# A change to a kernel

A Trainium2 kernel in raw Bass for eight cores. Each change is traced through the code before it is run; then its result is given, and at the end why.

## The inputs

From the reference program:

~~~python
D_MODEL = 1024
BATCH = 8
SEQ = 2048
DEPTH = 4
N_MEM = 256
MLP_HIDDEN = 4 * D_MODEL
RMS_EPS = 1e-6
LN_EPS = 1e-5
MASK_VALUE = -1e30
MIN_FORGET = 1e-20
N_MIXERS = 3
LAYER_KINDS = tuple(i % N_MIXERS for i in range(DEPTH))
N_PER_KIND = tuple(LAYER_KINDS.count(k) for k in range(N_MIXERS))
HGRN_HEAD_DIM = 128
HGRN_HEADS = D_MODEL // HGRN_HEAD_DIM
HGRN_WIDTH = HGRN_HEADS * HGRN_HEAD_DIM
HGRN_CHUNK = 64
SWA_HEAD_DIM = 64
SWA_Q_HEADS = D_MODEL // SWA_HEAD_DIM
SWA_KV_HEADS = 2
SWA_GROUP = SWA_Q_HEADS // SWA_KV_HEADS
SWA_WINDOW = 128
SWA_BLOCK = SWA_WINDOW
SWA_Q_WIDTH = SWA_Q_HEADS * SWA_HEAD_DIM
SWA_KV_WIDTH = SWA_KV_HEADS * SWA_HEAD_DIM
ROPE_THETA = 10000.0
CONV_DIM = D_MODEL
CONV_WIDTH = 31
XA_HEADS = 4
XA_HEAD_DIM = 128
XA_WIDTH = XA_HEADS * XA_HEAD_DIM
A_IN = 4 * HGRN_WIDTH + XA_WIDTH
B_IN = SWA_Q_WIDTH + 2 * SWA_KV_WIDTH + XA_WIDTH
C_IN = 2 * CONV_DIM + XA_WIDTH
kernel_name = "hybrid_hgrn2_swa_conformer_trunk"
def setup_inputs(seed: int = 0) -> dict:
    key = jax.random.key(seed)
    ks = iter(jax.random.split(key, 64))
    def nrm(shape, scale):
        return scale * jax.random.normal(next(ks), shape, jnp.float32)
    def gain(shape):
        return 1.0 + 0.05 * jax.random.normal(next(ks), shape, jnp.float32)
    NA, NB, NC = N_PER_KIND
    res = 0.5
    offsets = jax.random.randint(next(ks), (BATCH, 1), 0, 4096, dtype=jnp.int32)
    positions = offsets + jnp.arange(SEQ, dtype=jnp.int32)[None, :]
    return {
        "x": nrm((BATCH, SEQ, D_MODEL), 1.0),
        "mem": nrm((BATCH, N_MEM, D_MODEL), 1.0),
        "positions": positions,
        "norm_mix_g": gain((DEPTH, D_MODEL)),
        "norm_mlp_g": gain((DEPTH, D_MODEL)),
        "mem_norm_g": gain((DEPTH, D_MODEL)),
        "xa_w_kv": nrm((DEPTH, D_MODEL, 2 * XA_WIDTH), D_MODEL ** -0.5),
        "xa_q_norm_g": gain((DEPTH, XA_HEAD_DIM)),
        "xa_k_norm_g": gain((DEPTH, XA_HEAD_DIM)),
        "mlp_w_up": nrm((DEPTH, D_MODEL, MLP_HIDDEN), D_MODEL ** -0.5),
        "mlp_w_down": nrm((DEPTH, MLP_HIDDEN, D_MODEL), res * MLP_HIDDEN ** -0.5),
        "hgrn_lb_logits": nrm((DEPTH, HGRN_WIDTH), 0.5),
        "a_w_in": nrm((NA, D_MODEL, A_IN), D_MODEL ** -0.5),
        "a_o_norm_g": gain((NA, HGRN_WIDTH)),
        "a_w_out": nrm((NA, HGRN_WIDTH + XA_WIDTH, D_MODEL), res * (HGRN_WIDTH + XA_WIDTH) ** -0.5),
        "b_w_in": nrm((NB, D_MODEL, B_IN), D_MODEL ** -0.5),
        "b_q_norm_g": gain((NB, SWA_HEAD_DIM)),
        "b_k_norm_g": gain((NB, SWA_HEAD_DIM)),
        "b_sinks": nrm((NB, SWA_Q_HEADS), 0.5),
        "b_w_out": nrm((NB, SWA_Q_WIDTH + XA_WIDTH, D_MODEL), res * (SWA_Q_WIDTH + XA_WIDTH) ** -0.5),
        "c_w_in": nrm((NC, D_MODEL, C_IN), D_MODEL ** -0.5),
        "c_conv_w": nrm((NC, CONV_WIDTH, CONV_DIM), CONV_WIDTH ** -0.5),
        "c_conv_b": nrm((NC, CONV_DIM), 0.02),
        "c_ln_g": gain((NC, CONV_DIM)),
        "c_ln_b": nrm((NC, CONV_DIM), 0.02),
        "c_w_out": nrm((NC, CONV_DIM + XA_WIDTH, D_MODEL), res * (CONV_DIM + XA_WIDTH) ** -0.5),
    }
~~~

## The kernel

This version passes the check below. Parts that the changes do not touch are left out, as marked.

~~~python
import contextlib
import math
import numpy as np
import concourse.bass as bass
import concourse.mybir as mybir
from concourse.bass_utils import run_bass_kernel_spmd
F32 = mybir.dt.float32
BF16 = mybir.dt.bfloat16
I32 = mybir.dt.int32
AF = mybir.ActivationFunctionType
ALU = mybir.AluOpType
D = 1024
# ... lines 13 to 81 left out
def pack_vecs(inp):
    vp = VecPack()
    for l in range(DEPTH):
        vp.add_feat("nmix%d" % l, inp["norm_mix_g"][l])
        vp.add_feat("nmlp%d" % l, inp["norm_mlp_g"][l])
        vp.add_feat("nmem%d" % l, inp["mem_norm_g"][l])
        vp.add_feat("xaq%d" % l, inp["xa_q_norm_g"][l])
        vp.add_feat("xak%d" % l, inp["xa_k_norm_g"][l])
        vp.add_feat("lbl%d" % l, inp["hgrn_lb_logits"][l])
    for i in range(2):
        vp.add_feat("aon%d" % i, inp["a_o_norm_g"][i])
    vp.add_feat("bq", np.tile(inp["b_q_norm_g"][0], 2))
    vp.add_feat("bk", np.tile(inp["b_k_norm_g"][0], 2))
    sk = np.asarray(inp["b_sinks"][0], np.float32)[HEAD_ORDER]
    vp.add("sink", np.tile(sk[None, :], (128, 1)))
    vp.add("cbp", np.repeat(np.asarray(inp["c_conv_b"][0], np.float32).reshape(64, 16).T, 8, axis=0))
    vp.add_feat("lng", inp["c_ln_g"][0])
    vp.add_feat("lnb", inp["c_ln_b"][0])
    return vp
# ... lines 101 to 110 left out
def layer_weights(inp, l):
# ... lines 112 to 126 left out
        win = w[:, np.concatenate(cols)]
        wo = np.asarray(inp["b_w_out"][idx])
        wout = wo[np.concatenate(hc + [np.arange(1024, 1536)])]
    else:
        w = np.asarray(inp["c_w_in"][idx])
        cols = []
        for c in range(8):
            cols.append(np.arange(c * 128, (c + 1) * 128))
            cols.append(np.arange(1024 + c * 128, 1024 + (c + 1) * 128))
        cols.append(np.arange(2048, 2560))
        win = w[:, np.concatenate(cols)]
        wout = inp["c_w_out"][idx]
    return {
        "win%d" % l: np.ascontiguousarray(win, dtype=np.float32),
        "wout%d" % l: np.ascontiguousarray(wout, dtype=np.float32),
        "wup%d" % l: np.ascontiguousarray(inp["mlp_w_up"][l], dtype=np.float32),
        "wdn%d" % l: np.ascontiguousarray(inp["mlp_w_down"][l], dtype=np.float32),
        "wkv%d" % l: np.ascontiguousarray(inp["xa_w_kv"][l], dtype=np.float32),
# ... lines 145 to 151 stand in the diff
          "lnsqD": "ln_dve", "lnmm": "ln_dve", "lnvar": "ln_dve", "lnsubD": "ln_dve", "lnmul": "ln_dve",
          "lnsqP": "ln_pool", "lnsubP": "ln_pool", "gE": "glu_act", "gL": "glu_act", "gS": "glu_act",
          "sden": "sden_dve", "srec": "sden_dve"}
class Signals:
    def __init__(self, nc, stack, known, order):
        self.order = {} if order is None else order
        self.nc = nc
        self.stack = stack
        self.known = known
        self.sem = {}
        self.total = {}
        self.value = {}
    def handle(self, name):
        name = SHARED.get(name, name)
        if name not in self.sem:
            self.sem[name] = self.stack.enter_context(self.nc.semaphore("s_" + name))
            self.total[name] = 0
        return self.sem[name]
    def up(self, name, key, by=1):
        s = self.handle(name)
        assert (name, key) not in self.value, (name, key)
        shared = SHARED.get(name, name)
        self.total[shared] += by
        self.value[name, key] = self.total[shared]
        self.order.setdefault((name, key), len(self.order))
        return s, by
    def at(self, name, key):
        return self.handle(name), 1 if self.known is None else self.known[name, key]
# ... lines 180 to 183 left out
    def wait_ge(self, sem, value):
        if sem is None or self.passed.get(sem.name, 0) >= value:
            return
        self.passed[sem.name] = value
        self.e.wait_ge(sem, value)
# ... lines 189 to 207 left out
def build_pass(vidx, nv, known, ended, order):
# ... lines 209 to 234 left out
    kxa = sbuf("kxa", [128, 4, 256], BF16)
    vxa = sbuf("vxa", [128, 2, 512], BF16)
    rmem = sbuf("rmem", [128, 256], F32)
    small = sbuf("small", [128, 112], F32)
# ... lines 239 to 241 left out
    ps = stack.enter_context(nc.psum_tensor("ps", [128, 8, 512], F32))
    sig = Signals(nc, stack, known, order)
    up, at = sig.up, sig.at
# ... lines 245 to 259 left out
    def mx(block, off, shape, dtype):
        o = (block * T * 2 + off) // 4
        assert o + words(shape, dtype) <= 12 * T // 2
        return shaped(mixw[:, o:o + words(shape, dtype)], shape, dtype)
    def V(name, j=0):
        c = vidx[name] + j
        return vec[:, c:c + 1]
# ... lines 267 to 279 left out
    def hold(b, name, key):
        before = emptied.get(b)
        emptied[b] = (name, key)
        return at(*before) if before else (None, 0)
# ... lines 284 to 329 left out
        for hp in range(4):
# ... lines 331 to 335 left out
        for _ in range(n):
# ... lines 337 to 366 left out
    def nm_bufs(w, g):
        if w == 0:
            return mx(0, 0, [8, GS], BF16), mx(4, 2048 * (g % 2), [GS], F32)
# ... lines 370 to 372 left out
    def nm_sqf(c):
        return mx(0, 2048 * c, [GS], F32)
    def nm_four(q):
        return mx(7, 2048 + 1024 * q, [GS], BF16)
    def nm_sqf_act(act, l, g, cs):
        for c in cs:
# ... lines 379 to 381 left out
            act.e.activation(nm_sqf(c), xT[:, c, gs(g)], AF.Square).then_inc(*up("nsqA", (l, 0, g, c)))
# ... lines 383 to 394 left out
    def nm_sq_act(act, l, w, g, cs=range(8)):
        sq, _ = nm_bufs(w, g)
        if nm_fours(l, w, g):
            nm_sqf_act(act, l, g, cs)
# ... lines 399 to 403 left out
        for c in cs:
            if c not in nm_pool(l, w):
                act.wait_ge(*x_ready(l, w, g, c))
                act.e.activation(sq[:, c, :], xT[:, c, gs(g)], AF.Square).then_inc(*up("nsqA", (l, w, g, c)))
    def nm_sq_pool(pool, l, w, g, cs=None):
        sq, _ = nm_bufs(w, g)
# ... lines 410 to 413 left out
        for c in cs or nm_pool(l, w):
            pool.wait_ge(*x_ready(l, w, g, c))
            pool.e.tensor_tensor(sq[:, c, :], xT[:, c, gs(g)], xT[:, c, gs(g)], ALU.mult).then_inc(
                *up("nsqP", (l, w, g, c)))
    def nm_pe(pe, l, w, g, b):
        sq, _ = nm_bufs(w, g)
        pe.wait_ge(*hold(b, "nLn", (l, w, g)))
# ... lines 421 to 424 left out
        else:
            for c in range(8):
                pe.wait_ge(*at("nsqP" if c in nm_pool(l, w) else "nsqA", (l, w, g, c)))
                ins = pe.e.matmul(ps[:, b, :], onesb, sq[:, c, :], start=c == 0, stop=c == 7)
# ... lines 429 to 432 left out
        _, rs = nm_bufs(w, g)
# ... lines 434 to 438 left out
        act.wait_ge(*at("nLn", (l, w, g)))
        act.e.activation(rs, rs, AF.Exp, scale=-0.5).then_inc(*up("nrs", (l, w, g)))
    def nm_h_dve(dve, l, w, g, cs=range(8)):
        _, rs = nm_bufs(w, g)
        dve.wait_ge(*at("nrs", (l, w, g)))
        for c in cs:
            dve.e.scalar_tensor_tensor(hT[:, c, gs(g)], xT[:, c, gs(g)], V(("nmlp%d" if w else "nmix%d") % l, c), rs,
                                       ALU.mult, ALU.mult).then_inc(*up("nh", (l, w, g, c)))
    def h_ready(l, w, g):
        return at("nh", (l, w, g, 7))
    def kv_bufs(l, hp=0):
        if l == 0:
            return (mx(5, 0, [8, 256], F32), mx(7, 0, [8, 256], BF16), mx(5, 0, [2, 256], F32), mx(5, 2048, [2, 256], BF16))
        return (sc(16384, [8, 256], F32), sc(24576, [8, 256], BF16), mx(2, 2048 * hp, [2, 256], F32),
                mx(3, 1024 * hp, [2, 256], BF16))
    def kv_load_sp(sp, l):
        mf, _, _, _ = kv_bufs(l)
# ... lines 456 to 476 stand in the diff
            ins = acc(pe, ps[:, b, hh * 256:(hh + 1) * 256],
                      [(wt[:, kc, hh * 128:(hh + 1) * 128], memn[:, kc, :]) for kc in range(8)])
        ins.then_inc(*up("pe_kvk", (l, hp)))
        wl.done(wi, "pe_kvk", (l, hp))
        kv_bank[l, hp] = (b, b2)
    kv_bank = {}
    def kv_ones_pe(pe, l, hp):
# ... lines 484 to 490 stand in the diff
        act.wait_ge(*at("pe_kvk", (l, hp)))
        act.e.activation(ksq, ps[:, kv_bank[l, hp][0], :].rearrange("p (a b) -> p a b", a=2), AF.Square).then_inc(
            *up("kvsq", (l, hp)))
    def kv_rs_act(act, l, hp):
        _, _, krs, _ = kv_bufs(l, hp)
        act.wait_ge(*at("pe_kvs", (l, hp)))
        if l == 0 and hp > 0:
            act.wait_ge(*at("kxa", (l, hp - 1)))
        act.e.activation(krs, ps[:, kv_bank[l, hp][1], :].rearrange("p (a b) -> p a b", a=2), AF.Ln, bias=CC(C_EPSR),
                         scale=1.0 / 128).then_inc(*up("kvLn", (l, hp)))
        act.wait_ge(*at("kvLn", (l, hp)))
        act.e.activation(krs, krs, AF.Exp, scale=-0.5).then_inc(*up("kvrs", (l, hp)))
    def kv_keys_dve(dve, l, hp):
        _, _, krs, _ = kv_bufs(l, hp)
        b, _ = kv_bank[l, hp]
        dve.wait_ge(*at("kvrs", (l, hp)))
# ... lines 507 to 519 stand in the diff
                      [(memn[:, kc, m * 128:(m + 1) * 128], wt[:, kc, :]) for kc in range(8)])
        ins.then_inc(*up("pe_kvv", (l, vp)))
        wl.done(wi, "pe_kvv", (l, vp))
        kv_bank[l, 2 + vp] = (b, b)
    def kv_values_act(act, l, vp):
        b, _ = kv_bank[l, 2 + vp]
# ... lines 526 to 539 stand in the diff
        act.e.activation(rmem[:], ps[:, b, 0:256], AF.Ln, bias=CC(C_EPSR), scale=1.0 / D).then_inc(*up("rmemLn", 0))
        act.wait_ge(*at("rmemLn", 0))
        act.e.activation(rmem[:], rmem[:], AF.Exp, scale=-0.5).then_inc(*up("rmem", 0))
    def xa_bufs(l, j):
        o = 24064 + 5120 * (j % 2) if KINDS[l] == 2 else 5120 * (j % 3)
        return sc(o, [GS], BF16), sc(o + 1024, [GS], F32), sc(o + 3072, [2, GS], BF16)
    def xa_banks(l, j):
        return (3, 4, 5, 4, 7) if KINDS[l] == 2 else (5 * (j % 2), 1, 2, 4, 1)
    def xa_P_pe(pe, l, j):
        g, h = divmod(j, 4)
        wi = W["xw", l][h // 2]
        b = xa_banks(l, j)[0]
        pe.wait_ge(*hold(b, "xq", (l, j)))
        pe.wait_ge(*landed(wi))
        proj(pe, b, wtile(wi), (h % 2) * 128, g).then_inc(*up("pe_xP", (l, j)))
        if g == 3 and h % 2 == 1:
            wl.done(wi, "pe_xP", (l, j))
    def xa_SS_pe(pe, l, j):
        sq, _, _ = xa_bufs(l, j)
        b = xa_banks(l, j)[1]
        pe.wait_ge(*hold(b, "xLn", (l, j)))
        pe.wait_ge(*at("xsq", (l, j)))
        acc(pe, ps[:, b, :], [(onesb, sq)]).then_inc(*up("pe_xSS", (l, j)))
    def xa_SC_pe(pe, l, j):
        g, h = divmod(j, 4)
        b = xa_banks(l, j)[2]
        pe.wait_ge(*hold(b, "xE", (l, j)))
        pe.wait_ge(*hold(b + 1, "xE", (l, j)))
        pe.wait_ge(*at("xq", (l, j)))
        if j == 0:
            pe.wait_ge(*at("kxa", (l, 1)))
        for m in range(2):
            ins = acc(pe, ps[:, b + m, :], [(kxa[:, h, m * 128:(m + 1) * 128], mt(8 + h, g))])
        ins.then_inc(*up("pe_xSC", (l, j)))
    def xa_PV_pe(pe, l, j):
        g, h = divmod(j, 4)
        _, _, ee = xa_bufs(l, j)
        _, _, _, bn, bd = xa_banks(l, j)
        pe.wait_ge(*hold(bd, "xLd", (l, j)))
# ... lines 579 to 585 stand in the diff
    def xa_sq_act(act, l, j):
        sq, _, _ = xa_bufs(l, j)
        act.wait_ge(*at("pe_xP", (l, j)))
        act.e.activation(sq, ps[:, xa_banks(l, j)[0], :], AF.Square).then_inc(*up("xsq", (l, j)))
    def xa_ln_act(act, l, j):
        _, rs, _ = xa_bufs(l, j)
        act.wait_ge(*at("pe_xSS", (l, j)))
        n = 2 if KINDS[l] == 2 else 3
        if j >= n:
            act.wait_ge(*at("xo", (l, j - n)))
        act.e.activation(rs, ps[:, xa_banks(l, j)[1], :], AF.Ln, bias=CC(C_EPSR), scale=1.0 / 128).then_inc(
            *up("xLn", (l, j)))
    def xa_ex_act(act, l, j):
        _, rs, _ = xa_bufs(l, j)
        act.wait_ge(*at("xLn", (l, j)))
        act.e.activation(rs, rs, AF.Exp, scale=-0.5).then_inc(*up("xrs", (l, j)))
    def xa_E_act(act, l, j):
        _, _, ee = xa_bufs(l, j)
# ... lines 604 to 607 left out
        _, rs, _ = xa_bufs(l, j)
# ... lines 609 to 612 left out
    def xa_q_dve(dve, l, j):
        g, h = divmod(j, 4)
        _, rs, _ = xa_bufs(l, j)
        dve.wait_ge(*at("xrs", (l, j)))
        dve.e.tensor_tensor(mt(8 + h, g), ps[:, xa_banks(l, j)[0], :], rs, ALU.mult).then_inc(*up("xq", (l, j)))
    def xa_o_dve(dve, l, j):
        g, h = divmod(j, 4)
        _, rs, _ = xa_bufs(l, j)
        dve.wait_ge(*at("xrd", (l, j)))
        dve.e.tensor_tensor(mt(8 + h, g), ps[:, xa_banks(l, j)[3], :], rs, ALU.mult).then_inc(*up("xo", (l, j)))
# ... lines 623 to 635 left out
    def opm_pe(pe, l, u, b):
        o, g = opm_unit(l, u)
        wi = W["ob", l][o // 2]
        pe.wait_ge(*hold(b, "opm", (l, u)))
# ... lines 640 to 658 left out
    def opx_pe(pe, l, g, o, b):
        wi = W["ws", l][o // 4]
        pe.wait_ge(*hold(b, "opx", (l, g, o)))
# ... lines 662 to 687 left out
    def up_pe(pe, l, hp, j, g):
        wi = W["up", l, hp][j // 2]
        b = next_bank()
        pe.wait_ge(*hold(b, "relu", (l, hp, j, g)))
# ... lines 692 to 698 left out
    def up_act(act, l, hp, j, g):
# ... lines 700 to 706 left out
        act.e.activation(hid(hp, j)[:, gs(g)], r, AF.Square).then_inc(*up("hid", (l, hp, j, g)))
    def dn_pe(pe, l, hp, o, g):
        wi = W["dn", l, hp][o // 2]
        b = next_bank()
        pe.wait_ge(*hold(b, "dnadd", (l, hp, o, g)))
# ... lines 712 to 730 left out
        for hp in range(4):
# ... lines 732 to 747 left out
        for hp in range(4):
# ... lines 749 to 767 left out
    def op_and_mlp_dve(dve, l):
# ... lines 769 to 775 left out
        for hp in range(4):
            if hp == 1 and l + 1 < DEPTH:
                kv_memn_dve(dve, l + 1)
# ... lines 779 to 816 left out
    rp_pos, rp_a1, rp_a2, rp_a3 = mx(4, 0, [GS], I32), mx(4, 2048, [GS], F32), mx(5, 0, [GS], F32), mx(5, 2048, [GS], F32)
# ... lines 818 to 823 left out
    def rope_dve(dve):
# ... lines 825 to 827 left out
        for g in range(NG):
# ... lines 829 to 831 left out
            dve.e.tensor_scalar(rp_a1, rp_a1, CC(C_INVF), None, ALU.mult).then_inc(*up("rpang", (g, 0)))
            for w in range(2):
# ... lines 834 to 836 left out
                dve.e.tensor_scalar(rp_a2, rp_a1, 1.0 / TWO_PI, MAGIC, ALU.mult, ALU.add).then_inc(*up("rpstep", (g, w, 0)))
# ... lines 838 to 842 left out
                dve.e.scalar_tensor_tensor(rp_a3, rp_a2, -C1, rp_a1, ALU.mult, ALU.add).then_inc(*up("rpstep", (g, w, 2)))
# ... lines 844 to 847 left out
                dve.e.scalar_tensor_tensor(rp_a3, rp_a2, -C2, rp_a3, ALU.mult, ALU.add).then_inc(*up("rpstep", (g, w, 3)))
# ... lines 849 to 853 left out
    def sink_act(act):
        act.e.activation(small[:, 64:80], vec[:, vidx["sink"]:vidx["sink"] + 16], AF.Exp).then_inc(*up("esink", 0))
    NU = 8 * NG
    def lb_act(act):
        e_ = small[:, 24:56].rearrange("p (l c) -> p l c", l=4)
        for ll in range(4):
            act.e.activation(e_[:, ll, :], vec[:, vidx["lbl%d" % ll]:vidx["lbl%d" % ll] + 8], AF.Exp).then_inc(*up("lbexp", ll))
    def lb_dve(dve):
        e_ = small[:, 24:56].rearrange("p (l c) -> p l c", l=4)
        tot, lb, oml = small[:, 56:64], small[:, 8:16], small[:, 16:24]
# ... lines 864 to 872 left out
        dve.e.tensor_tensor(lb, lb, tot, ALU.mult).then_inc(*up("lbs", 4))
        dve.wait_ge(*at("lbs", 4))
        dve.e.tensor_scalar(oml, lb, -1.0, 1.0, ALU.mult, ALU.add).then_inc(*up("lbs", 5))
        dve.e.tensor_scalar(small[:, 96:104], lb, -1.0, 1e-20, ALU.mult, ALU.add).then_inc(*up("lbs", 6))
    def hg_FG(k):
        return mx(8, 4096 * (k % 3), [2, GS], F32)
    def hg_LF(k):
        return mx(11, 2048 * (k % 2), [GS], F32)
# ... lines 881 to 887 left out
    def hg_H(k):
        o = 14464 + 7168 * (k % 2)
        return {"qq": sc(o, [2, GS], BF16), "r1": sc(o, [GS], F32), "kk": sc(o + 2048, [4, 256], BF16),
                "am": sc(o + 2048, [4, 128], BF16), "k2t": sc(o + 4096, [4, 128], BF16), "sq": sc(o + 4096, [GS], BF16),
# ... lines 892 to 896 left out
    BF_, BG_, BQ_, BV_, BA_, BK_, BO_, BT_ = range(8)
    def hg_pe(pe, l):
        fill = iter(range(8))
        for i in range(NU + 3):
            if i < NU:
# ... lines 902 to 904 left out
                pe.wait_ge(*hold(BF_, "hE1", (l, i)))
                if h == 0:
                    proj_behind_norm(pe, BF_, wf, 0, l, 0, g)
                else:
                    proj(pe, BF_, wf, 0, g)
                if l == 0 and i < 3:
                    nm_pe(pe, 0, 0, i + 1, BO_)
            else:
                opm_pe(pe, l, next(fill), BF_)
            if i >= 3:
                hg_o_pe(pe, l, i - 3)
            if i < NU:
                pe.wait_ge(*hold(BG_, "hsgt", (l, i)))
                proj(pe, BG_, wf, 128, g).then_inc(*up("pe_hFG", (l, i)))
                if g == 3:
                    wl.done(W["fg", l][h], "pe_hFG", (l, i))
            else:
                opm_pe(pe, l, next(fill), BG_)
            if i >= 3:
                k = i - 3
                pe.wait_ge(*hold(BQ_, "hLnS", (l, k)))
                pe.wait_ge(*at("hSQ", (l, k)))
                acc(pe, ps[:, BQ_, :], [(onesb, hg_H(k)["sq"])]).then_inc(*up("pe_hSS", (l, k)))
            if 0 <= i - 2 < NU:
# ... lines 929 to 931 left out
                pe.wait_ge(*hold(BA_, "ham", (l, k)))
# ... lines 933 to 937 left out
                pe.wait_ge(*hold(BT_, "hk2t", (l, k)))
# ... lines 939 to 942 left out
            if 0 <= i - 1 < NU:
# ... lines 944 to 947 left out
                pe.wait_ge(*hold(BV_, "hvtk", (l, k)))
# ... lines 949 to 952 left out
            if 0 <= i - 2 < NU:
                k = i - 2
                H = hg_H(k)
                pe.wait_ge(*hold(BK_, "hST", (l, k, hg_end(k))))
                pe.wait_ge(*at("hk2t", (l, k)))
                pe.wait_ge(*at("hvtk", (l, k)))
                for c in range(4):
                    ins = acc(pe, ps[:, BK_, c * 128:(c + 1) * 128], [(H["k2t"][:, c, :], H["vtk"][:, c, :])])
                ins.then_inc(*up("pe_hKV", (l, k)))
            if 0 <= i - 1 < NU:
                pe.wait_ge(*hold(BQ_, "hqe", (l, i - 1)))
                proj(pe, BQ_, wq, 0, (i - 1) % 4).then_inc(*up("pe_hQ", (l, i - 1)))
                if (i - 1) % 4 == 3:
                    wl.done(W["qv", l][(i - 1) // 4], "pe_hQ", (l, i - 1))
            elif i > NU:
                opm_pe(pe, l, next(fill), BQ_)
            if l > 0 and i == 0:
                nm_pe(pe, l, 0, 3, BO_)
                kv_keys_pe(pe, l, 0, BA_, BT_)
                kv_keys_pe(pe, l, 1, BK_, BO_)
                kv_values_pe(pe, l, 0, BV_)
                kv_values_pe(pe, l, 1, BQ_)
# ... lines 975 to 987 stand in the diff
        pe.wait_ge(*at("ham", (l, k)))
        pe.wait_ge(*at("hsbf", (l, k)))
        pe.wait_ge(*at("hqs", (l, k)))
        for c in range(4):
            ins = acc(pe, ps[:, BO_, c * 128:(c + 1) * 128],
                      [(H["vtk"][:, c, :], H["am"][:, c, :]), (H["sbf"][:, c, :], H["qq"][:, 1, c * 128:(c + 1) * 128])])
# ... lines 994 to 999 stand in the diff
                act.e.activation(hg_H(k)["sq"], ps[:, BO_, :], AF.Square).then_inc(*up("hSQ", (l, k)))
            if l == 0 and i < 3:
                nm_sq_act(act, 0, 0, i + 1)
                nm_rs_act(act, 0, 0, i + 1)
            if i < NU:
                fg = hg_FG(i)
                act.wait_ge(*at("pe_hFG", (l, i)))
                if i >= 3:
                    act.wait_ge(*at("hkk", (l, i - 3)))
                    act.wait_ge(*at("hsgt", (l, i - 3)))
                act.e.activation(fg, ps[:, BF_:BF_ + 2, :], AF.Exp, scale=-1.0).then_inc(*up("hE1", (l, i)))
                if l > 0 and i == 0:
                    nm_rs_act(act, l, 0, 3)
            if 0 <= i - 2 < NU:
                k = i - 2
                act.wait_ge(*at("pe_hT", (l, k)))
                act.e.activation(hg_H(k)["k2t"], ps[:, BT_, 0:256].bitcast(BF16).rearrange("p (a b) -> p a b", a=4),
                                 AF.Copy).then_inc(*up("hk2t", (l, k)))
            if i >= 3:
                k = i - 3
                r1 = hg_H(k)["r1"]
                act.wait_ge(*at("pe_hSS", (l, k)))
                act.e.activation(r1, ps[:, BQ_, :], AF.Ln, bias=CC(C_EPSR), scale=1.0 / 128).then_inc(*up("hLnS", (l, k)))
                act.wait_ge(*at("hLnS", (l, k)))
                act.e.activation(r1, r1, AF.Exp, scale=-0.5).then_inc(*up("hrs", (l, k)))
            if i < NU:
                act.wait_ge(*at("hE1", (l, i)))
                act.e.activation(fg, fg, AF.Ln, bias=1.0).then_inc(*up("hL1", (l, i)))
                if l > 0 and i == 0:
                    kv_sq_act(act, l, 0)
# ... lines 1030 to 1032 left out
                else:
                    act.e.activation(fg, fg, AF.Exp, scale=-1.0).then_inc(*up("hE2", (l, i)))
                    if i == 0:
                        kv_sq_act(act, l, 1)
            if 0 <= i - 1 < NU:
                k = i - 1
                ex = hg_EX(k)["all"]
                act.wait_ge(*at("hee", (l, k)))
                act.e.activation(ex, ex, AF.Exp).then_inc(*up("hEx", (l, k)))
            if i < NU:
                act.wait_ge(*at("hlf", (l, i)))
                if l == 0:
                    act.e.activation(fg[:, 0, :], fg[:, 0, :], AF.Exp, scale=-1.0).then_inc(*up("hE2", (l, i)))
                else:
                    h = i // 4
                    act.e.activation(hg_LF(i), hg_LF(i), AF.Ln, bias=small[:, 8 + h:9 + h]).then_inc(*up("hL3", (l, i)))
            if 0 <= i - 1 < NU:
                k = i - 1
                act.wait_ge(*at("pe_hV", (l, k)))
                act.e.activation(hg_H(k)["vtk"], ps[:, BV_, :].rearrange("p (a b) -> p a b", a=4), AF.Copy,
                                 scale=-1.0).then_inc(*up("hvtk", (l, k)))
            if l > 0 and i == 0:
                for n in range(2):
# ... lines 1056 to 1071 stand in the diff
            if 0 <= i - 2 < NU:
                k = i - 2
                h = k // 4
                H, X = hg_H(k), hg_EX(k)
                dve.wait_ge(*at("hEx", (l, k)))
                dve.wait_ge(*at("hE2", (l, k)))
                if k >= 2:
                    dve.wait_ge(*at("pe_hO", (l, k - 2)))
                dve.e.scalar_tensor_tensor(H["kk"].rearrange("p i (r t) -> p (i r) t", r=2)[:, :, 0:64],
                                           hg_FG(k)[:, 0, :].rearrange("p (c t) -> p c t", c=8), 1.0,
                                           X["k"].rearrange("p (c t) -> p c t", c=8),
                                           ALU.subtract, ALU.mult).then_inc(*up("hkk", (l, k)))
                dve.wait_ge(*at("pe_hQ", (l, k)))
                if k >= 2:
                    dve.wait_ge(*at("hmix", (l, k - 2)))
                if l == 0:
                    dve.e.tensor_tensor(H["qq"][:, 0, :], ps[:, BQ_, :], X["q"], ALU.mult).then_inc(*up("hqe", (l, k)))
                else:
                    dve.e.scalar_tensor_tensor(H["qq"][:, 0, :], ps[:, BQ_, :], small[:, 16 + h:17 + h], X["q"], ALU.mult,
                                               ALU.mult).then_inc(*up("hqe", (l, k)))
            if 0 <= i - 1 < NU:
                k = i - 1
                dve.wait_ge(*(at("hlf", (l, k)) if l == 0 else at("hL3", (l, k))))
# ... lines 1095 to 1100 stand in the diff
                        kv_keys_dve(dve, l, n)
            if 0 <= i - 2 < NU:
                k = i - 2
                dve.wait_ge(*at("pe_hT", (l, k)))
                dve.e.tensor_tensor(hg_H(k)["am"], ps[:, BA_, :].rearrange("p (a b) -> p a b", a=4),
                                    maskA[:, None, :].to_broadcast([128, 4, 128]), ALU.mult).then_inc(*up("ham", (l, k)))
            if 0 <= i - 2 < NU:
                k = i - 2
                g = k % 4
                r0 = (4 * k) % 8
                dve.wait_ge(*at("pe_hKV", (l, k)))
                if g == 0:
                    dve.wait_ge(*at("hS0", (l, k)))
                for c in range(hg_end(k) + 1):
                    if c > 0 or g > 0:
                        dve.wait_ge(*at("hST", (l, k, c - 1) if c > 0 else (l, k - 1, 3)))
                    if c == 0 and k >= 2:
                        dve.wait_ge(*at("hsbf", (l, k - 2)))
                    if c == 3 and k >= 1:
                        dve.wait_ge(*at("hsbf", (l, k - 1)))
                    dve.e.scalar_tensor_tensor(hg_S[:, (r0 + c + 1) % 8, :], hg_S[:, r0 + c, :], hg_EX(k)["c"][:, c, 1:2],
                                               ps[:, BK_, c * 128:(c + 1) * 128], ALU.mult, ALU.add).then_inc(
                                                   *up("hST", (l, k, c)))
            if i >= 3:
# ... lines 1125 to 1127 left out
                dve.e.tensor_tensor(r1, ps[:, BO_, :], r1, ALU.mult).then_inc(*up("hr1", (l, k)))
            if l == 0 and i < 3:
                nm_h_dve(dve, 0, 0, i + 1, range(4))
            if i < NU:
                h = i // 4
                fg, lf = hg_FG(i), hg_LF(i)
                if l == 0:
                    dve.wait_ge(*at("hL1", (l, i)))
                    dve.e.tensor_scalar(lf, fg[:, 0, :], -1.0, LN_MIN, ALU.mult, ALU.max).then_inc(*up("hlf", (l, i)))
                    dve.wait_ge(*at("hE2g", (l, i)))
                else:
                    dve.wait_ge(*at("hE2", (l, i)))
                    dve.e.scalar_tensor_tensor(lf, fg[:, 0, :], small[:, 16 + h:17 + h],
                                               small[:, 96 + h:97 + h].to_broadcast([128, GS]), ALU.mult, ALU.max).then_inc(
                                                   *up("hlf", (l, i)))
                if i >= 4:
                    dve.wait_ge(*at("hmix", (l, i - 4)))
                dve.e.scalar_tensor_tensor(hg_SG(i), ps[:, BG_, :], V("aon%d" % idx, h), fg[:, 1, :], ALU.mult,
# ... lines 1146 to 1155 stand in the diff
        for i in range(NU + 3):
            if i == 0:
                if l > 0:
                    pool.wait_ge(*at("hE1", (l, 0)))
                pool.e.memset(hg_rr[:, 0:1], 0.0).then_inc(*up("hrr0", l))
                pool.wait_ge(*at("hrr0", l))
            if l == 0 and i < 3:
                nm_sq_pool(pool, 0, 0, i + 1)
            if 2 <= i <= NU + 1:
                load_until(pool, "pe_hQ", (l, i - 2))
            if 0 <= i - 2 < NU:
                k = i - 2
                H, ee = hg_H(k), hg_EX(k)["c"]
                kk = H["kk"]
                pool.wait_ge(*at("hkk", (l, k)))
                pool.e.tensor_tensor(kk[:, :, 64:128], kk[:, :, 0:64], ee[:, :, 2:3].to_broadcast([128, 4, 64]),
                                     ALU.mult).then_inc(*up("hkk2", (l, k)))
                pool.wait_ge(*at("hqe", (l, k)))
                qe, qs = H["qq"][:, 0, :], H["qq"][:, 1, :]
                pool.e.tensor_tensor(qs.rearrange("p (i r t) -> p i r t", r=2, t=64), qe.rearrange("p (i r t) -> p i r t", r=2, t=64),
                                     ee[:, :, 0:2][:, :, :, None].to_broadcast([128, 4, 2, 64]), ALU.mult).then_inc(
                                         *up("hqs", (l, k)))
            if l > 0 and i == 1:
                load_until(pool, "pe_kvk", (l, 1))
# ... lines 1180 to 1206 left out
            if i >= 3:
# ... lines 1208 to 1213 left out
                if l == 0 and k == 20:
                    pool.wait_ge(*at("pe_kvv", (0, 1)))
                pool.e.tensor_tensor(mt(h, g), hg_H(k)["r1"], hg_SG(k), ALU.mult).then_inc(*up("hmix", (l, k)))
# ... lines 1217 to 1310 left out
    sw_vtk = mx(10, 0, [16, 2, 65], BF16)
# ... lines 1312 to 1315 left out
    def sw_A(v, m):
        a = (2 * v + m) % 4
        o = 4160 + 544 * a
        return sc((12288, 14336, 24576, 26624)[a], [2, GS], BF16), mx(10, o, [2, 128], BF16), mx(10, o + 512, [4], F32)
    def sw_dst(u):
        return mt(8, u) if u < 4 else mt((u - 4) // 4, (u - 4) % 4)
    def sw_scores_pe(pe, l, v, m):
        c, g = divmod(v - 4, 4)
        ee, _, _ = sw_A(v, m)
        b = 4 + 2 * m
        i0 = 4 * g + 2 * m
        pe.wait_ge(*hold(b, "sE", (l, v, m)))
        pe.wait_ge(*hold(b + 1, "sE", (l, v, m)))
# ... lines 1329 to 1344 left out
    def sw_out_pe(pe, l, v, m):
        c, g = divmod(v - 4, 4)
        ee, _, _ = sw_A(v, m)
        i0 = 4 * g + 2 * m
        pe.wait_ge(*hold(3, "so", (l, v, m)))
# ... lines 1350 to 1360 left out
    def sw_proj_pe(pe, l, i):
# ... lines 1362 to 1365 left out
        pe.wait_ge(*hold(i % 2, "sqn", (l, i)))
# ... lines 1367 to 1369 left out
        if i < 4:
            pe.wait_ge(*hold(3, "svtk", (l, g)))
# ... lines 1372 to 1380 left out
    def sw_pe(pe, l):
        fill = iter(range(8))
        sw_proj_pe(pe, l, 0)
        for i in range(NSU + 3):
# ... lines 1385 to 1387 left out
            if i < NSU:
                pe.wait_ge(*hold(2, "sLn", (l, i)))
# ... lines 1390 to 1399 left out
            if 0 <= i - 1 < NSU:
                b = sw_rb(i - 1)
                pe.wait_ge(*hold(b, "st2", (l, i - 1)))
# ... lines 1403 to 1408 left out
            if i < 2:
                kv_keys_pe(pe, l, i, 4 + i, 6)
            if i in (2, 3):
                kv_ones_pe(pe, l, i - 2)
            if i in (3, 4):
                kv_values_pe(pe, l, i - 3, 3)
            if 4 <= v - 1 < NSU:
                pe.wait_ge(*hold(2, "scp", (l, v - 1)))
# ... lines 1417 to 1426 left out
    def sw_act(act, l):
        for i in range(NSU + 3):
            v = i - 2
            if i < NSU:
                sq, _, rs, _ = sw_Q(i)
                act.wait_ge(*at("pe_sP", (l, i)))
                act.e.activation(sq, ps[:, i % 2, :], AF.Square).then_inc(*up("ssq", (l, i)))
# ... lines 1434 to 1452 left out
            if i in (1, 2):
                kv_sq_act(act, l, i - 1)
            if i in (3, 4):
                kv_rs_act(act, l, i - 3)
            if i in (4, 5):
                kv_values_act(act, l, i - 4)
    def sw_exp_act(act, l, v, m):
        ee, _, _ = sw_A(v, m)
# ... lines 1461 to 1463 left out
    def sw_o_dve(dve, l, v, m):
        c = (v - 4) // 4
        _, o_, dn = sw_A(v, m)
# ... lines 1467 to 1471 left out
        dve.e.tensor_tensor(d4, po[:, :, :, 64], small[:, 64 + 2 * c:66 + 2 * c][:, None, :].to_broadcast([128, 2, 2]),
# ... lines 1473 to 1478 left out
        dve.e.tensor_tensor(o_.rearrange("p b (h d) -> p b h d", h=2), po[:, :, :, 0:64],
                            d4[:, :, :, None].to_broadcast([128, 2, 2, 64]), ALU.mult).then_inc(*up("so", (l, v, m)))
    def sw_dve(dve, l):
        for i in range(NSU + 3):
# ... lines 1483 to 1485 left out
            if 0 <= i - 1 < NSU:
# ... lines 1487 to 1492 left out
                dve.e.scalar_tensor_tensor(qn, ps[:, u % 2, :], V("bk" if u < 4 else "bq"), rs, ALU.mult, ALU.mult).then_inc(
# ... lines 1494 to 1498 left out
            if 0 <= i - 1 < NSU:
# ... lines 1500 to 1503 left out
                dve.e.tensor_tensor(t2, ps[:, sw_rb(u), :], sinT[:, gs(g)], ALU.mult).then_inc(*up("st2", (l, u)))
# ... lines 1505 to 1512 left out
            if i in (3, 4):
                kv_keys_dve(dve, l, i - 3)
            for u in {NSU: (0, 1), NSU + 1: (2, 3), NSU + 2: (4, 5, 6, 7)}.get(i, ()):
                opm_dve(dve, l, u)
    def sw_pool(pool, l):
        pool.wait_ge(*at("pe_sP", (l, 0)))
        pool.e.memset(sw_vtk[:, :, :, 64:65], 1.0).then_inc(*up("svone", l))
        for i in range(NSU + 1):
            if 0 <= i - 1 < NSU:
# ... lines 1522 to 1525 left out
                pool.e.tensor_tensor(rs, qn, cosT[:, gs(u % 4)], ALU.mult).then_inc(*up("st1", (l, u)))
# ... lines 1527 to 1543 left out
    def cv_u2(c):
        return mx(5, 4160 * (c % 2), [8, UW], BF16)
    blk5 = blkm.rearrange("p (c q) -> p c q", c=16)[:, None, :, :].to_broadcast([128, NSH, 16, PH])
    def cv_pe(pe, l):
        for n in range(max(NCV, XAEND)):
            j, odd = divmod(n - XA0, 2)
            if n < 32:
# ... lines 1551 to 1555 left out
                pe.wait_ge(*hold(1, "gE", n))
# ... lines 1557 to 1561 left out
            if n < 32:
                pe.wait_ge(*hold(0, "gu", n))
# ... lines 1564 to 1567 left out
            if 0 <= m < 32:
                c, a = m // 4, 2 * (m % 4)
                pe.wait_ge(*hold(2, "cvev", (m, 1)))
# ... lines 1571 to 1581 left out
            if n == 0:
                nm_pe(pe, l, 0, 3, 7)
                kv_keys_pe(pe, l, 0, 3, 7)
                kv_keys_pe(pe, l, 1, 4, 5)
                kv_values_pe(pe, l, 0, 5)
                kv_values_pe(pe, l, 1, 6)
            if n == 1:
                for i in range(2):
                    kv_ones_pe(pe, l, i)
    def cv_act(act, l):
        for n in range(max(NCV, XAEND)):
# ... lines 1593 to 1609 left out
            if 0 <= m < 32:
# ... lines 1611 to 1616 left out
                for k in range(2):
                    act.e.activation(y2[:, (a + k) % 4, :], ps[:, 2, k * TP:(k + 1) * TP], AF.Identity,
                                     bias=V("cbp", c * 8 + a + k)).then_inc(*up("cvev", (m, k)))
# ... lines 1620 to 1623 left out
            if n == 0:
                nm_rs_act(act, l, 0, 3)
                for i in range(2):
                    kv_sq_act(act, l, i)
                for i in range(2):
                    kv_values_act(act, l, i)
            if n == 1:
                for i in range(2):
                    kv_rs_act(act, l, i)
    def cv_dve(dve, l):
        for n in range(max(NCV, XAEND)):
            j, odd = divmod(n - XA0, 2)
            m = n - LAG + 1
            if 0 <= m < 32:
# ... lines 1638 to 1641 left out
                for k in range(2):
                    kv = cv_kt(c)[:, (a + k) * KROW:(a + k + 1) * KROW].rearrange("p (d q) -> p d q", d=NSH)[:, :, None, :]
                    dve.e.tensor_tensor(cv_wm(m, k), kv.to_broadcast([128, NSH, 16, PH]), blk5, ALU.mult).then_inc(
                        *up("cvwm", (m, k)))
            if n < 32:
# ... lines 1647 to 1651 left out
                dve.e.tensor_tensor(cv_u(c)[:, :, 64 * g:64 * g + 64], ps[:, 0, :].rearrange("k (s p) -> k p s", p=PH),
                                    cv_t(n).rearrange("k (s p) -> k p s", p=PH), ALU.mult).then_inc(*up("gu", n))
# ... lines 1654 to 1659 left out
            if n == 2:
                for i in range(2):
                    kv_keys_dve(dve, l, i)
# ... lines 1663 to 1715 left out
    def ln_bufs(g):
        o = 10240 * (g % 2)
        return {"sq": [sc(o + 1024 * i, [GS], BF16) for i in (0, 1, 4, 5, 6, 7, 8, 9)], "mu": sc(o + 2048, [GS], F32),
# ... lines 1719 to 1721 left out
    def ln_pe(pe, l, g):
# ... lines 1723 to 1725 left out
        pe.wait_ge(*hold(b1, "lnmu", g))
# ... lines 1727 to 1730 left out
        pe.wait_ge(*hold(b2, "lnvar", g))
        for c in range(8):
            pe.wait_ge(*at("lnsq" + LN_ENG[c], (g, c)))
            ins = pe.e.matmul(ps[:, b2, :], onesb, L["sq"][c], start=c == 0, stop=c == 7)
        ins.then_inc(*up("pe_lnq", g))
    def ln_act(act, l, g):
        L = ln_bufs(g)
        b1, b2 = ln_bank[g]
        for c in range(8):
            if LN_ENG[c] == "A":
# ... lines 1741 to 1743 left out
                act.e.activation(L["sq"][c], mt(c, g), AF.Square).then_inc(*up("lnsqA", (g, c)))
# ... lines 1745 to 1750 left out
        for c in range(8):
            act.wait_ge(*at("lnmul", (g, c)))
            act.e.activation(mt(c, g), L["t"][c % 3], AF.Silu, bias=V("lnb", c), scale=V("lng", c)).then_inc(
                *up("cvsilu", (l, g, c)))
    def ln_dve(dve, l, g):
        L = ln_bufs(g)
        b1, b2 = ln_bank[g]
        for c in range(8):
            if LN_ENG[c] == "D":
# ... lines 1760 to 1762 left out
                dve.e.tensor_tensor(L["sq"][c], mt(c, g), mt(c, g), ALU.mult).then_inc(*up("lnsqD", (g, c)))
        dve.wait_ge(*at("lnmu", g))
        dve.wait_ge(*at("pe_lnq", g))
        dve.e.tensor_tensor(L["t"][0], L["mu"], L["mu"], ALU.mult).then_inc(*up("lnmm", g))
        dve.wait_ge(*at("lnmm", g))
        dve.e.scalar_tensor_tensor(L["t"][0], ps[:, b2, :], 1.0 / D, L["t"][0], ALU.mult, ALU.subtract).then_inc(*up("lnvar", g))
        dve.wait_ge(*at("lnrs", g))
        for c in range(8):
# ... lines 1771 to 1778 left out
            dve.e.tensor_tensor(t, t, L["rs"], ALU.mult).then_inc(*up("lnmul", (g, c)))
    def ln_pool(pool, l, g):
        L = ln_bufs(g)
        for c in range(8):
            if LN_ENG[c] == "P":
# ... lines 1784 to 1786 left out
                pool.e.tensor_tensor(L["sq"][c], mt(c, g), mt(c, g), ALU.mult).then_inc(*up("lnsqP", (g, c)))
# ... lines 1788 to 1808 left out
    with stack, nc.Block() as block:
        @block.tensor
        def _(e):
            pe = Lane(e)
            pe.wait_ge(*at("cstb", 0))
            nm_pe(pe, 0, 0, 0, BO_)
# ... lines 1815 to 1903 left out
    _, first, wl = build_pass(vidx, nv, None, None, None)
    _, second, _ = build_pass(vidx, nv, None, wl.ends, first.order)
    nc, _, _ = build_pass(vidx, nv, second.value, wl.ends, first.order)
    return nc
_CACHE = {}
def kernel(**inputs):
    inp = inputs
    vp = pack_vecs(inp)
    vecs = vp.build()
    if "nc" not in _CACHE:
        _CACHE["nc"] = build_program(vp.idx, vecs.shape[1])
# ... lines 1915 to 1932 left out
~~~

## The check

Each version is built for the chip and then run in the instruction-level simulator with its race detector on. The run must end, and the outputs must be finite and agree with the reference within bounds. A version can fail by a data race, a semaphore race, a deadlock, NaN or inf, wrong values, a read of memory that it has not written, or a refusal by the build. The simulator fills memory that was never written with NaN and refuses most reads of bytes that still belong to an earlier tile.

## Change 1, to the kernel above

~~~diff
--- before.py
+++ after.py
@@ -145,7 +145,7 @@
     }
 WIN_COLS = {0: 4608, 1: 1792, 2: 2560}
 SHARED = {"lbexp": "start_act", "esink": "start_act",
-          "memsq": "kv_act", "rmemLn": "kv_act", "rmem": "kv_act", "kvsq": "kv_act", "kvLn": "kv_act", "kvrs": "kv_act",
+          "memsq": "kv_dve", "kvraw": "kv_dve", "kvsqD": "kv_dve", "vxaD": "kv_dve", "rmemLn": "kv_act", "rmem": "kv_act", "kvsq": "kv_act", "kvLn": "kv_act", "kvrs": "kv_act",
           "hrr0": "fill_pool", "hS0": "fill_pool", "svone": "fill_pool", "u2pad": "fill_pool",
           "rpang": "rope_dve", "rpstep": "rope_dve", "rppos": "rope_dve", "rpred": "rope_dve",
           "lnsqA": "ln_act", "lnmu": "ln_act", "lnLn": "ln_act", "lnrs": "ln_act",
@@ -456,21 +456,22 @@
         if l > 0:
             sp.wait_ge(*h_ready(l - 1, 1, 3))
         sp.e.dma_start(out=mf, in_=mem_d.rearrange("k p t -> p k t")).then_inc(*up("memx", l, 16))
-    def kv_memn_dve(dve, l):
+    def kv_memn_dve(dve, l, cs=range(8)):
         mf, memn, _, _ = kv_bufs(l)
         dve.wait_ge(*at("memx", l))
         if l == 0:
             dve.wait_ge(*at("rmem", 0))
-        dve.e.tensor_scalar(small[:, 2:3], V("xak%d" % l), V("xaq%d" % l), 128.0 ** -0.5, ALU.mult, ALU.mult).then_inc(
-            *up("kgain", l))
-        for c in range(8):
+        if 0 in cs:
+            dve.e.tensor_scalar(small[:, 2:3], V("xak%d" % l), V("xaq%d" % l), 128.0 ** -0.5, ALU.mult, ALU.mult).then_inc(
+                *up("kgain", l))
+        for c in cs:
             dve.e.scalar_tensor_tensor(memn[:, c, :], mf[:, c, :], V("nmem%d" % l, c), rmem[:], ALU.mult, ALU.mult).then_inc(
                 *up("memn", (l, c)))
     def kv_keys_pe(pe, l, hp, b, b2):
         _, memn, _, ksq = kv_bufs(l, hp)
         wi = W["kv", l][hp]
         wt = wtile(wi)
-        pe.wait_ge(*hold(b, "kxa", (l, hp)))
+        pe.wait_ge(*hold(b, "kxa" if l > 0 else "kvraw", (l, hp)))
         pe.wait_ge(*at("memn", (l, 7)))
         pe.wait_ge(*landed(wi))
         for hh in range(2):
@@ -484,7 +485,7 @@
         _, _, _, ksq = kv_bufs(l, hp)
         b2 = kv_bank[l, hp][1]
         pe.wait_ge(*hold(b2, "kvLn", (l, hp)))
-        pe.wait_ge(*at("kvsq", (l, hp)))
+        pe.wait_ge(*at("kvsq" if l > 0 else "kvsqD", (l, hp)))
         acc(pe, ps[:, b2, :], [(onesb, ksq)]).then_inc(*up("pe_kvs", (l, hp)))
     def kv_sq_act(act, l, hp):
         _, _, _, ksq = kv_bufs(l, hp)
@@ -507,13 +508,16 @@
         dve.wait_ge(*at("kgain", l))
         if l > 0:
             dve.wait_ge(*at("pe_xPV", (l - 1, 15)))
-        dve.e.scalar_tensor_tensor(kxa[:, 2 * hp:2 * hp + 2, :], ps[:, b, :].rearrange("p (a b) -> p a b", a=2),
+        if l == 0:
+            dve.wait_ge(*at("kvraw", (l, hp)))
+        raw = kv_raw if l == 0 else ps[:, b, :].rearrange("p (a b) -> p a b", a=2)
+        dve.e.scalar_tensor_tensor(kxa[:, 2 * hp:2 * hp + 2, :], raw,
                                    small[:, 2:3], krs, ALU.mult, ALU.mult).then_inc(*up("kxa", (l, hp)))
     def kv_values_pe(pe, l, vp, b):
         _, memn, _, _ = kv_bufs(l)
         wi = W["kv", l][2 + vp]
         wt = wtile(wi)
-        pe.wait_ge(*hold(b, "vxa", (l, vp)))
+        pe.wait_ge(*hold(b, "vxa" if l > 0 else "vxaD", (l, vp)))
         pe.wait_ge(*landed(wi))
         for m in range(2):
             ins = acc(pe, ps[:, b, m * 256:(m + 1) * 256],
@@ -526,14 +530,34 @@
         act.wait_ge(*at("pe_kvv", (l, vp)))
         act.e.activation(vxa[:, :, vp * 256:(vp + 1) * 256], ps[:, b, :].rearrange("p (a b) -> p a b", a=2),
                          AF.Copy).then_inc(*up("vxa", (l, vp)))
-    def rmem_act_sq(act):
+    def memsq_dve(dve, p):
         mf, sq, _, _ = kv_bufs(0)
-        act.wait_ge(*at("memx", 0))
-        act.e.activation(sq, mf, AF.Square).then_inc(*up("memsq", 0))
+        dve.wait_ge(*at("memx", 0))
+        m = mf[:, 2 * p:2 * p + 2, :]
+        dve.e.tensor_tensor(sq[:, 2 * p:2 * p + 2, :], m, m, ALU.mult).then_inc(*up("memsq", p))
+    kv_raw = mx(6, 0, [2, 256], F32)
+    def kv_raw_dve(dve, hp):
+        b = kv_bank[0, hp][0]
+        dve.wait_ge(*at("pe_kvk", (0, hp)))
+        dve.wait_ge(*at("memn", (0, 7)))
+        if hp > 0:
+            dve.wait_ge(*at("kxa", (0, hp - 1)))
+        dve.e.tensor_copy(kv_raw, ps[:, b, :].rearrange("p (a b) -> p a b", a=2)).then_inc(*up("kvraw", (0, hp)))
+    def kv_sq_dve(dve, hp):
+        _, _, _, ksq = kv_bufs(0)
+        dve.wait_ge(*at("kvraw", (0, hp)))
+        if hp > 0:
+            dve.wait_ge(*at("pe_kvs", (0, hp - 1)))
+        dve.e.tensor_tensor(ksq, kv_raw, kv_raw, ALU.mult).then_inc(*up("kvsqD", (0, hp)))
+    def kv_values_dve(dve, vp):
+        b, _ = kv_bank[0, 2 + vp]
+        dve.wait_ge(*at("pe_kvv", (0, vp)))
+        dve.e.tensor_copy(vxa[:, :, vp * 256:(vp + 1) * 256], ps[:, b, :].rearrange("p (a b) -> p a b", a=2)).then_inc(
+            *up("vxaD", (0, vp)))
     def rmem_pe(pe, b):
         _, sq, _, _ = kv_bufs(0)
         pe.wait_ge(*hold(b, "rmemLn", 0))
-        pe.wait_ge(*at("memsq", 0))
+        pe.wait_ge(*at("memsq", 3))
         acc(pe, ps[:, b, 0:256], [(onesb, sq[:, c, :]) for c in range(8)]).then_inc(*up("pe_rmem", 0))
     def rmem_act(act, b):
         act.wait_ge(*at("pe_rmem", 0))
@@ -579,7 +603,7 @@
         pe.wait_ge(*hold(bn, "xo", (l, j)))
         pe.wait_ge(*at("xE", (l, j)))
         if j == 0:
-            pe.wait_ge(*at("vxa", (l, 1)))
+            pe.wait_ge(*at("vxa" if l > 0 else "vxaD", (l, 1)))
         acc(pe, ps[:, bd, :], [(onesb, ee[:, m, :]) for m in range(2)])
         acc(pe, ps[:, bn, :], [(vxa[:, m, h * 128:(h + 1) * 128], ee[:, m, :]) for m in range(2)]).then_inc(
             *up("pe_xPV", (l, j)))
@@ -975,13 +999,13 @@
                 kv_ones_pe(pe, l, 0)
                 kv_ones_pe(pe, l, 1)
             if l == 0 and i == 5:
-                rmem_pe(pe, BG_)
-            if l == 0 and 8 <= i < 12:
-                if i < 10:
-                    kv_keys_pe(pe, 0, i - 8, BG_, BF_)
-                    kv_ones_pe(pe, 0, i - 8)
-                else:
-                    kv_values_pe(pe, 0, i - 10, BG_)
+                rmem_pe(pe, BO_)
+            if l == 0 and i in (8, 10):
+                kv_keys_pe(pe, 0, i // 2 - 4, BO_, BO_)
+            if l == 0 and i in (9, 11):
+                kv_ones_pe(pe, 0, i // 2 - 4)
+            if l == 0 and i in (12, 13):
+                kv_values_pe(pe, 0, i - 12, BO_)
     def hg_o_pe(pe, l, k):
         H = hg_H(k)
         pe.wait_ge(*hold(BO_, "hr1", (l, k)))
@@ -994,6 +1018,10 @@
         ins.then_inc(*up("pe_hO", (l, k)))
     def hg_act(act, l):
         for i in range(NU + 3):
+            if l == 0 and i == 6:
+                rmem_act(act, BO_)
+            if l == 0 and i in (10, 12):
+                kv_rs_act(act, 0, i // 2 - 5)
             if i >= 3:
                 k = i - 3
                 act.wait_ge(*at("pe_hO", (l, k)))
@@ -1056,16 +1084,6 @@
                     kv_values_act(act, l, n)
                 for n in range(2):
                     kv_rs_act(act, l, n)
-            if l == 0 and i == 4:
-                rmem_act_sq(act)
-            if l == 0 and i == 5:
-                rmem_act(act, BG_)
-            if l == 0 and 8 <= i < 12:
-                if i < 10:
-                    kv_sq_act(act, 0, i - 8)
-                    kv_rs_act(act, 0, i - 8)
-                else:
-                    kv_values_act(act, 0, i - 10)
     def hg_dve(dve, l):
         idx = KINDS[:l].count(0)
         for i in range(NU + 3):
@@ -1095,6 +1113,10 @@
                 if k >= 1:
                     dve.wait_ge(*at("hee", (l, k - 1)))
                 dve.e.tensor_tensor_scan(hg_BB, chm, hg_LF(k), 0.0, ALU.mult, ALU.add).then_inc(*up("hscan", (l, k)))
+                if l == 0 and i in (9, 11):
+                    kv_raw_dve(dve, i // 2 - 4)
+                if l == 0 and i in (13, 14):
+                    kv_values_dve(dve, i - 13)
                 if l > 0 and i == 1:
                     nm_h_dve(dve, l, 0, 3)
                     for n in range(2):
@@ -1146,10 +1168,15 @@
                                            ALU.mult).then_inc(*up("hsgt", (l, i)))
             if l == 0 and i < 3:
                 nm_h_dve(dve, 0, 0, i + 1, range(4, 8))
-            if l == 0 and i == 7:
-                kv_memn_dve(dve, 0)
-            if l == 0 and 8 <= i < 10:
-                kv_keys_dve(dve, 0, i - 8)
+            if l == 0 and i in (3, 4):
+                for p in range(2):
+                    memsq_dve(dve, 2 * (i - 3) + p)
+            if l == 0 and i in (6, 7):
+                kv_memn_dve(dve, 0, range(4 * (i - 6), 4 * (i - 6) + 4))
+            if l == 0 and i in (9, 11):
+                kv_sq_dve(dve, i // 2 - 4)
+            if l == 0 and i in (10, 12):
+                kv_keys_dve(dve, 0, i // 2 - 5)
             for u in {NU: (0, 1), NU + 1: (2, 3, 4), NU + 2: (5, 6, 7)}.get(i, ()):
                 opm_dve(dve, l, u)
     def hg_pool(pool, l):
~~~

### Trace

1. The hunks in order.
 - `SHARED`: `memsq` moves to `kv_dve`, joined by `kvraw`, `kvsqD`, `vxaD`.
 - `kv_memn_dve` gains `cs`; `kgain` is issued only when 0 is in `cs`.
 - `kv_keys_pe`, `kv_ones_pe`, `kv_values_pe`, `xa_PV_pe`: layer 0 uses the new names.
 - `kv_keys_dve`: layer 0 reads `kv_raw` instead of PSUM.
 - New DVE helpers `memsq_dve`, `kv_raw_dve`, `kv_sq_dve`, `kv_values_dve`; `kv_raw = mx(6, 0, [2, 256], F32)`; `rmem_pe` waits `memsq` 3.
 - `hg_pe`: layer-0 memory work moves from banks `BG_`/`BF_` (1/0) to `BO_` (6), at i = 5, 8 to 13.
 - `hg_act`: `rmem_act` at the start of i=6, `kv_rs_act` at the start of i=10 and 12; the old block is removed.
 - `hg_dve`: raw copies after the scan at i=9, 11; values at 13, 14; squares, memn and keys at iteration ends.

2. Semaphore counts on `kv_dve`. DVE program order gives memsq 0..3 = 1..4 (i=3, 4), kvraw0 = 5, kvsqD0 = 6 (i=9), kvraw1 = 7, kvsqD1 = 8 (i=11), vxaD = 9, 10 (i=13, 14). Every increment comes from one engine, whose queue the Trainium skill calls strict FIFO (the PSUM page). `kv_act` in layer 0 keeps only rmemLn, rmem, kvLn, kvrs, kvLn, kvrs, all ACT. No semaphore has two producing engines. `kvsq` and `vxa` are raised only for l>0, and the printed l=0 waits on them are renamed; the last is `"vxa" if l > 0 else "vxaD"`. Any left-out use cannot be judged.

3. Buffers. A block is T*2 = 4096 bytes. `mf` fills blocks 5 and 6, 1024 bytes per chunk; `sq` and `memn` share block 7; `krs` is block 5 bytes 0..2047; `ksq` is block 5 bytes 2048..3071; `kv_raw` is block 6 bytes 0..2047, which is mf chunks 4 and 5. Can the copy overwrite mf before memn reads it? `dve.wait_ge(*at("memn", (0, 7)))` stands before the copy. `ksq` over chunk 2 follows `kvraw`, hence memn. `krs` on ACT follows pe_kvs, which follows kvsqD. These overlays are ordered.

4. Block 7 as `sq`. Earlier it may hold `nm_four` (from byte 2048). memsq starts at the end of DVE i=3; at i=2 the same queue ran `nm_h_dve(dve, 0, 0, 3, ...)`, which waits `nrs`, which follows `nLn` and that norm's matmul. Any four-sums were therefore read. Then memn over `sq`: the first half at i=6 waits `rmem` 0, which follows rmemLn, which follows pe_rmem, the reader of `sq`. All four squares are complete because `rmem_pe` waits value 4. The data arrives by `memx`, which both `memsq_dve` and memn wait for.

5. `kv_raw` reuse. Could kvraw1 overwrite data still being read? It waits `kxa` (0,0), issued at DVE i=10's end, itself behind kvrs, pe_kvs and kvsqD0. Both readers are finished. `kv_sq_dve(1)` waits pe_kvs (0,0) before rewriting `ksq`. `kv_rs_act(1)` retains the `kxa` (0,0) wait before rewriting `krs`. Same-engine read-after-write pairs (copy to square, raw to keys) carry semaphore waits as well.

6. Bank 6, first trip. At PE i=5, `hg_o_pe(2)` leaves `hr1` (0,2) as the emptier; `rmem_pe` waits for it. `hr1` follows hrs, hSS and hSQ, so ACT's read is over too. DVE reaches hr1(2) at i=5 needing pe_hQ(3), pe_hT(3), pe_hKV(3), pe_hSS(2), all issued earlier on PE. At PE i=6 `hg_o_pe(3)` holds on rmemLn; ACT issues it at the top of i=6, ahead of its wait on pe_hO(3). Placed after that wait it would lock; as placed it does not.

7. Bank 6, middle trip. At PE i=8's end the keys go in behind hr1(5). PE i=9 `hg_o_pe(6)` waits kvraw0. DVE i=9 before the copy needs hEx(7), hE2(7), pe_hO(5), pe_hQ(7), hmix(5), hlf(8): PE no later than i=8. The copy runs before hr1(6), which needs hO(6), so the placement after the scan is on the right side. At PE i=9's end `kv_ones_pe` waits hr1(6), then kvsqD0 at the end of DVE i=9. That needs pe_hFG(9), hL1, hE2g and pool's hmix(5), nothing from PE i=10. PE i=10 `hg_o_pe(7)` waits kvLn0, issued at the top of ACT i=10. ACT i=9's tail needs pe_hV(8) and hlf(9), both available. The second head pair repeats this at 10, 11, 12.

8. Last trips. Values at PE i=12's end hold hr1(9); PE i=13 `hg_o_pe(10)` waits vxaD0, issued mid DVE i=13 after pe_hQ(11) and pe_hO(9). Values 1: PE 13, then DVE 14 ahead of hO(11). Only one engine touches bank 6 between holds, so no bank conflict appears. Banks 0 and 1 fall back to plain hE1 and hsgt holds.

9. Does mix output reach blocks 5 to 7 too early? `hmix` at k=20 (pool i=23) waits `pe_kvv` (0,1), now issued at PE i=13, after both pe_kvs. The last krs read is kxa1 at DVE i=12, long before the chain feeding hmix(20). Layer 0's attention waits kxa (0,1) and vxaD (0,1).

10. Weight slots. Key tile 1 ends at i=10 rather than 9, and value tiles at 12 and 13 rather than 10 and 11. `load_until(pool, "pe_hQ", (l, i - 2))` and `wl.ends` are derived from the traced order. If a tile wanted at PE i=12 or 13 inherited value tile 0's slot, its load would come too late and lock. The slot list and loader are left out, so the printed code does not show such a dependence.

11. Legality. `tensor_copy` and `tensor_tensor` run on DVE from PSUM or SBUF into SBUF; at most one PSUM input is used. Shapes are [128,2,256] throughout. `kv_raw` ends inside block 6. The default `range(8)` keeps layers above 0 unchanged, including `kgain`.

12. Forecast: the riskiest new access is `kv_raw` over mf, closed by the `memn` (0,7) wait; the riskiest ordering is bank 6 shared with hg_o, closed by ACT and DVE evacuations standing before their waits on the following pe_hO. The residue is the unseen slot reuse. A pass is expected.

Verdict before the run: it passes the check (chance of passing: 80 in 100).

### Result

The version passed the check. It also gave the right result on a Trainium2 chip.

## Why change 1 passed

A near version deadlocked:

~~~text
DeadlockException: Deadlock detected!
simulate(): machine quiescent with 5 timeline(s) still parked — deadlock:
  Core 0: PE waits for ACT, ACT waits for PE.
  Core 0: PE is stuck at I-603 (EventSemaphore, just after kernel.py:350): s_kv_act (Sem132) is 0 and must be >= 1. ACT I-22728 (Activation, kernel.py:564) would add 1, but comes 3 instructions after I-22725, where ACT is stuck; 23 more instructions would add to it.
  Core 0: ACT is stuck at I-22725 (EventSemaphore, just before kernel.py:1024): s_pe_hO (Sem122) is 3 and must be >= 4. PE I-614 (Matmult, kernel.py:350) would add 1, but comes 11 instructions after I-603, where PE is stuck; 60 more instructions would add to it.
[cut]
~~~

From that version to this one:

~~~diff
--- before.py
+++ after.py
@@ -1019,4 +1019,8 @@
     def hg_act(act, l):
         for i in range(NU + 3):
+            if l == 0 and i == 6:
+                rmem_act(act, BO_)
+            if l == 0 and i in (10, 12):
+                kv_rs_act(act, 0, i // 2 - 5)
             if i >= 3:
                 k = i - 3
@@ -1026,8 +1030,4 @@
                 nm_sq_act(act, 0, 0, i + 1)
                 nm_rs_act(act, 0, 0, i + 1)
-            if l == 0 and i == 6:
-                rmem_act(act, BO_)
-            if l == 0 and i in (10, 12):
-                kv_rs_act(act, 0, i // 2 - 5)
             if i < NU:
                 fg = hg_FG(i)
~~~

The place most easily broken is bank `BO_`, which layer 0's memory work now shares with `hg_o_pe`. At PE i=5 `rmem_pe(pe, BO_)` registers `rmemLn` as the bank's emptier. At PE i=6 `hg_o_pe(3)` must therefore wait for that ACT instruction before it can raise `pe_hO` for k=3.

In this version `hg_act` runs `rmem_act(act, BO_)` at the top of i=6. Its `pe_rmem` was issued by PE at i=5, so ACT can finish it before `act.wait_ge(*at("pe_hO", (l, k)))`.

The near version issues the same call after that wait. Its message shows the cycle: PE waits for `s_kv_act` >= 1 at 0, and ACT waits for `s_pe_hO` >= 4 at 3. The adding ACT instruction comes 3 instructions after the stuck one. The names `rmemLn` and k=3 are read from the code and agree with the counts.

The deciding rule comes from code and message: an engine whose queue holds the emptying of a bank must reach it before a wait on the bank's next fill. `kv_rs_act` at i=10 and 12 moved for the same reason; that they too would have locked was not run.

The buffer overlay holds as well: `kv_raw` lies over `mf` chunks 4 and 5, and `kv_raw_dve` waits for `memn` (0,7) first.

The trace in hindsight. The forecast was right. Step 6 decided it: it named the `rmemLn` hold at PE i=6 and said that a placement after the pe_hO(3) wait would lock, which the near version's run then showed.

Step 8 is false in "Only one engine touches bank 6 between holds". Between `hg_o_pe` and `hr1`, ACT reads the bank for `hSQ` and DVE reads it for `hr1`, so with PE there are three engines. They are ordered by `pe_hO`, `hSQ`, `pe_hSS` and `hrs`, so the conclusion stands.

Step 10 rested on the left-out weight slots and loader; the pass settles that no lock or race from them showed in this run. The other recounted values agree with the code.

To carry over. When work on one engine is moved into a PSUM bank that another chain refills, check that the instruction emptying the bank stands, in its own engine's queue, before any wait on the next fill.
